# A change to a kernel

A Trainium2 kernel in Tile. Each change is traced through the code before it is run; then its result is given, and at the end why.

## The inputs

From the reference program:

~~~python
D_MODEL = 1024
BATCH = 1
SEQ = 256
DEPTH = 2
D_SSM = D_MODEL // 2
SSM_GROUP = 16
SSM_GROUPS = D_SSM // SSM_GROUP
SSM_STATE = 64
DT_MIN = 1e-3
DT_MAX = 1e-1
D_ATTN = D_MODEL - D_SSM
HEAD_DIM = 64
N_HEADS = D_ATTN // HEAD_DIM
MOBA_BLOCK = 256
MOBA_TOPK = 3
Q_CHUNK = 32
REL_BUCKETS = 32
REL_MAX_DIST = 128
CONV_WIDTH = 31
D_CONV = D_MODEL
FFN_HIDDEN = 2816
FFN_CONV_WIDTH = 3
N_EVEN = (DEPTH + 1) // 2
N_ODD = DEPTH // 2
EPS = 1e-6
_first_inputs = first_inputs
_narrow_inputs = first_inputs
GRID_W = 64
CTX_LEN = 256
N_MIXERS = 2
N_MLA = (DEPTH + 1) // 2
N_HYENA = DEPTH // 2
MLA_HEADS = 16
QK_NOPE = 64
QK_ROPE = 32
QK_DIM = QK_NOPE + QK_ROPE
V_HEAD = 64
Q_LORA = 512
KV_LORA = 256
ROPE_THETA = 10000.0
Q_BLOCK = 128
HY_BANDS = 16
HY_POS_DIM = 1 + 2 * HY_BANDS
HY_FILTER_HIDDEN = 64
HY_DECAY_SLOW = math.log(100.0) / 1.5
HY_DECAY_FAST = math.log(100.0) / 0.3
HY_FILTER_INIT = 0.02
D_FF = 2816
F32 = jnp.float32
_drawn_inputs = setup_inputs
def setup_inputs(seed=0):
    out = dict(first_inputs(seed))
    for name, value in second_inputs(seed + 1).items():
        if name != "x":
            out[name + "_2"] = value
    return out
def setup_inputs(seed=0):
    import zlib
    import numpy as np
    out = dict(_drawn_inputs(seed))
    spreads = {}
    factors = {'ctx_2': 8.0,
     'c_ctx_2': 8.0,
     'mod_b_2': 8.0,
     'norm_mix_g_2': 8.0,
     'norm_ffn_g_2': 22.964,
     'mla_w_dq_2': 8.0,
     'mla_g_q_2': 8.0,
     'mla_w_uq_2': 8.0,
     'mla_w_dkv_2': 6.514,
     'mla_g_kv_2': 8.0,
     'mla_w_uk_2': 8.0,
     'mla_w_uv_2': 6.418,
     'mla_w_o_2': 6.906,
     'hy_b_in_2': 8.0,
     'hy_conv_b_2': 8.0,
     'hy_f_b1_2': 4.041,
     'hy_f_freq1_2': 8.0,
     'hy_f_b2_2': 3.249,
     'hy_f_freq2_2': 8.0,
     'hy_decay_2': 4.539,
     'hy_b_out_2': 64.0,
     'ffn_conv_b_2': 61.019}
    for name, (base, spread) in spreads.items():
        noise = np.random.default_rng([zlib.crc32(name.encode()), seed]).standard_normal(out[name].shape)
        drawn = base * np.exp(spread * noise) if base else spread * noise
        out[name] = jnp.asarray(drawn.astype(out[name].dtype))
    for name, factor in factors.items():
        out[name] = (out[name] * factor).astype(out[name].dtype)
    return out
~~~

## The kernel

This version passes the check below. Parts that the changes do not touch are left out, as marked.

~~~python
import itertools
import math
from contextlib import ExitStack, contextmanager, nullcontext
from functools import partial
import numpy as np
import concourse.bass as bass
import concourse.tile as tile
from concourse import mybir
F32 = mybir.dt.float32
F32R = mybir.dt.float32r
I32 = mybir.dt.int32
AF = mybir.ActivationFunctionType
# ... lines 13 to 15 left out
P = 128
# ... lines 17 to 22 left out
TWO_PI = 2.0 * math.pi
# ... lines 24 to 38 left out
def constants():
# ... lines 40 to 46 left out
    ang = 2 * np.pi * (((2 * f[:, None] + 1) * t[None, :]) % 1024) / 1024
    c["hy_fre"], c["hy_fim"] = kt(np.cos(ang)), kt(np.sin(ang))
    ang = 2 * np.pi * (((2 * f[:, None] + 1) * (2 * t[None, :128] + 1)) % 2048) / 2048
# ... lines 50 to 54 left out
    ang = 2 * np.pi * (((2 * f[:, None] + 1) * (2 * t[None, :] + 1)) % 1024) / 1024
    cosm, sinm = np.cos(ang), np.sin(ang)
    f, n = np.arange(32), np.arange(32)
    ang = 2 * np.pi * (((2 * f[:, None] + 1) * (2 * n[None, :] + 1)) % 256) / 256
# ... lines 59 to 65 left out
    for n in (256, 64):
        ang = 2 * np.pi * (((2 * np.arange(n // 2)[:, None] + 1) * tau[None, :]) % (2 * n)) / (2 * n)
# ... lines 68 to 72 left out
    wpos = (2.0 * math.pi * np.arange(T, dtype=f32) / T).astype(f32)
# ... lines 74 to 86 left out
    cs, sn = np.cos(an).astype(np.float64).T, np.sin(an).astype(np.float64).T
# ... lines 88 to 121 left out
def pack(inp):
# ... lines 123 to 140 left out
    for nm in ("ssm_a_re", "ssm_a_im"):
        add(nm, i[nm][0].reshape(16, 2, 64).transpose(1, 2, 0).reshape(P, 16))
    ld = np.broadcast_to(i["ssm_log_dt"][0].reshape(16, 2, 1), (16, 2, 64))
    add("ssm_log_dt", ld.transpose(1, 2, 0).reshape(P, 16))
    for nm in ("ssm_b_re", "ssm_b_im"):
        add(nm, i[nm][0].reshape(16, 2, 64, 16).transpose(1, 2, 0, 3).reshape(P, 256))
    for nm in ("ssm_c_re", "ssm_c_im"):
        add(nm, i[nm][0].reshape(16, 2, 16, 64).transpose(1, 3, 0, 2).reshape(P, 256))
# ... lines 149 to 160 left out
    for nm in ("cm_b_in", "cm_dw_b", "cm_ln_g", "cm_ln_b", "cm_b_out"):
        add(nm, col(i[nm][0]))
# ... lines 163 to 181 left out
    for j, nm in enumerate(("hy_f_b1_2", "hy_f_freq1_2", "hy_f_b2_2", "hy_f_freq2_2")):
        h64[:64, j] = h64[64:, j] = i[nm][0]
# ... lines 184 to 236 left out
class Front:
    late, blocks = 5, 12
    def __init__(self, net, x, layer, gain, sh):
        self.net, self.x, self.layer, self.gain, self.sh = net, x, layer, gain, sh
        self.n, self.rest, self.held, self.r = 0, [], [], None
    def chunk(self, k):
# ... lines 243 to 246 left out
        if k == self.late:
# ... lines 248 to 251 left out
            s2 = self.sh[:, :, None].to_broadcast([P, DC, 2])
            net.split(self.zh[:, :, T:], self.zl[:, :, T:], s2)
        for k in ks:
            x, zh, zl = self.x[:, k, :], self.zh[:, k, :T], self.zl[:, k, :T]
            nc.scalar.activation(zh, x, AF.Copy, scale=self.g[:, k : k + 1])
            nc.vector.scalar_tensor_tensor(zl, x, self.g[:, k : k + 1], zh.bitcast(F32), op0=ALU.mult, op1=ALU.subtract)
# ... lines 258 to 269 left out
    def block(self, ps, wh, wl, evac):
# ... lines 271 to 274 left out
        if self.n == 0 or self.n == self.spread:
            with net.tc.issue_after(net.last.ins):
                r = next(self.stats)
# ... lines 278 to 285 left out
        for ps, evac in self.held:
# ... lines 287 to 292 left out
        self.held = []
        ks, self.rest = self.rest[:1], self.rest[1:]
        if ks:
            net.scaled(self.x, ks, self.r, self.g, self.sh, self.hi, self.lo)
class Net:
# ... lines 298 to 309 left out
        self.per = e(tc.tile_pool(name="per", bufs=1, reuse_waits="tile"))
        self.raw = e(tc.tile_pool(name="raw", bufs=5, reuse_waits="tile"))
        self.raws = [(self.raw, "raw")]
        self.mraw = e(tc.tile_pool(name="mraw", bufs=3, reuse_waits="tile"))
        self.hip = e(tc.tile_pool(name="hip", bufs=3, reuse_waits="tile"))
        self.lop = e(tc.tile_pool(name="lop", bufs=3, reuse_waits="tile"))
        self.tmp = e(tc.tile_pool(name="tmp", bufs=3, reuse_waits="tile"))
        self.ps = e(tc.tile_pool(name="ps", bufs=1, reuse_waits="tile", space=bass.MemoryType.PSUM))
        self.dram = e(tc.tile_pool(name="dram", bufs=1, reuse_waits="tile", space=bass.MemoryType.DRAM))
    def parall(self, name):
        t, w = next((t, w) for t, w in zip((self.p0, self.p1, self.p2), self.where) if name in w)
# ... lines 321 to 324 left out
    def banks(self, **rings):
        with self.tc.tile_pool(name="bk", bufs=1, reuse_waits="tile", space=bass.MemoryType.PSUM) as p:
            self.bk = p, rings
            yield
# ... lines 329 to 335 left out
        return self.ps.tile([P, 512], F32, name="sx", tag="sx", bufs=1)
    def t(self, shape, ring, bufs=None, dt=F32, pool=None):
        bufs = bufs or {"e": 4, "n": 5}.get(ring, 3)
# ... lines 339 to 342 left out
    def split(self, hi, lo, src):
        nc = self.nc
        nc.scalar.activation(hi, src, AF.Copy)
        return nc.vector.tensor_tensor(lo, src, hi.bitcast(F32), op=ALU.subtract)
# ... lines 347 to 349 left out
            return self.raw.tile([P, 1024], F32, name="raw")
# ... lines 351 to 353 left out
    def wsplit(self, src):
        nc = self.nc
        _, k, m = src.shape
        raw = self.room()
        nc.sync.dma_start(raw[:, : k * m].rearrange("p (k m) -> p k m", m=m), src)
        hi = self.hip.tile([P, 1024], F32R, name="hi")
# ... lines 360 to 406 left out
    def reduce_arg(self, out, x, shape, name, pool):
# ... lines 408 to 410 left out
        nc.vector.tensor_scalar(k, k, MAGIC, None, op0=ALU.subtract)
# ... lines 412 to 414 left out
        nc.vector.tensor_scalar(out, out, math.pi, -math.pi, op0=ALU.min, op1=ALU.max)
    def row(self, j):
        c = self.per.tile([P, D], F32, name="crow")
        self.nc.sync.dma_start(c, self.d["c_rows"][j : j + 1, :].to_broadcast([P, D]))
        self.nc.scalar.activation(c, c, AF.Silu)
        return c
    def dotted_with(self, layer, a, b, row, out):
        nc = self.nc
        for u in range(a, b):
            w = self.mraw.tile([P, D], F32, name="mraw")
# ... lines 425 to 429 left out
            yield
    def vectors(self, names):
        cs = self.per.tile([P, DC, 43], F32, name="cs")
        self.nc.vector.memset(cs, 0.0)
        for j, nm in enumerate(names):
            self.nc.scalar.activation(cs[:, :, 11 + 12 * j], self.parall(nm), AF.Silu)
        return cs
    def modulation(self, layer, blocks, cs, outs):
# ... lines 438 to 443 left out
        def product(g, wt, src, last=False):
            nc.tensor.matmul(acc[g * 32 : g * 32 + 32, :], wt, src, start=(g not in begun), stop=last)
            begun.add(g)
        n = 0
        for b in blocks:
            for k0 in range(0, 8, 2):
# ... lines 450 to 457 left out
                if k0 % 4 and n < 8 * len(blocks):
                    yield
# ... lines 460 to 466 left out
        for j, out in enumerate(outs):
# ... lines 468 to 472 left out
        yield
# ... lines 474 to 479 left out
    def dot(self):
        if next(self.dots[0][1], self) is self:
# ... lines 482 to 484 left out
    def step(self):
        if next(self.pending[0][1], self) is self:
# ... lines 487 to 500 left out
    def fill(self, n, after=None):
# ... lines 502 to 509 left out
    def behind(self, steps):
        with self.tc.issue_after(self.last.ins):
            return next(steps, steps) is not steps
# ... lines 513 to 517 left out
    def sums(self, st, c0, sq):
        for t in range(2):
            for i, q in enumerate(sq):
# ... lines 521 to 523 left out
    def rsqrt(self, v, n=2):
        nc = self.nc
        y, u = (self.t([P, n], nm + (str(n) if n > 2 else "")) for nm in ("ny", "nu"))
# ... lines 527 to 533 left out
    def spread(self, r, y):
        for t in range(2):
            self.nc.tensor.matmul(r[:, t * P : (t + 1) * P], y[:, t : t + 1].to_broadcast([P, P]), self.ident,
                                  start=True, stop=True)
    def stats(self, sq, dim):
# ... lines 539 to 543 left out
        yield last
        r = self.sx()
        self.spread(r, y)
        yield r[:, :T]
    def rstd(self, sq, dim, before=0, behind=0):
        steps = self.stats(sq, dim)
        self.fill(before, self.last)
        self.fill(behind, next(steps))
        return next(steps)
    def stats2(self, sq, sq2, r1):
# ... lines 554 to 563 left out
        yield None
# ... lines 565 to 568 left out
        yield r[:, :T]
    def sumsq(self, sq, src, k, n, scale=1.0, pool=None):
# ... lines 571 to 573 left out
        nc.scalar.activation(s, src, AF.Square, scale=scale)
# ... lines 575 to 580 left out
    def scaled(self, x, n, r, g, sh, hi, lo):
        nc = self.nc
        for k in range(n) if isinstance(n, int) else n:
            t = self.t([P, T], "n")
            nc.vector.scalar_tensor_tensor(t, x[:, k, :], g[:, k : k + 1], r, op0=ALU.mult, op1=ALU.mult)
            if sh is None:
                last = self.split(hi[:, k, :], lo[:, k, :], t)
            else:
                nc.scalar.activation(hi[:, k, :], t, AF.Identity, bias=sh[:, k : k + 1])
                last = nc.vector.scalar_tensor_tensor(lo[:, k, :], t, sh[:, k : k + 1], hi[:, k, :].bitcast(F32),
                                                      op0=ALU.add, op1=ALU.subtract)
        return last
    def operand(self):
        return (self.per.tile([P, DC, T], F32R, name="hh"), self.per.tile([P, DC, T], F32R, name="hl"))
    def norm(self, x, sq, g, sh, fill, r=None):
        if r is None:
            r = self.rstd(sq, D, *fill)
        hi, lo = self.operand()
        self.scaled(x, DC, r, g, sh, hi, lo)
# ... lines 600 to 618 left out
    def taps(self, z, w, j, b, src, offs):
        nc = self.nc
        nc.scalar.activation(z, src, AF.Identity, bias=b[:, j : j + 1], scale=w[0][:, j : j + 1])
        for k, o in enumerate(offs[1:], 1):
            a, s = (slice(-o, T), slice(0, T + o)) if o < 0 else (slice(0, T - o), slice(o, T))
            nc.vector.scalar_tensor_tensor(z[:, a], src[:, s], w[k][:, j : j + 1], z[:, a], op0=ALU.mult, op1=ALU.add)
    @contextmanager
    def more(self, bufs):
        with self.tc.tile_pool(name="raw2", bufs=bufs, reuse_waits="tile") as p:
            self.raws.append((p, "raw2"))
            self.hold = 5
            yield
            self.raws.pop()
    def down(self, w, hi, lo, evac, every=1.0, then=None):
# ... lines 633 to 639 left out
    def ffn1(self, l, x, hi, lo, g2, sq, sq2=None, pool=None, mid=None, front=None, at={}, then=None):
        nc, d = self.nc, self.d
        with self.tc.tile_pool(name=f"ffn{l}", bufs=1, reuse_waits="tile") as fp:
# ... lines 643 to 663 left out
    def ffn2(self, l, x, hi, lo, g2, sq, mid, front=None):
        nc, d = self.nc, self.d
        with self.tc.tile_pool(name=f"ffn{l + 2}", bufs=1, reuse_waits="tile") as fp:
# ... lines 667 to 686 left out
    def softmax_t(self, s, nk, pth, ptl, qt, pool):
# ... lines 688 to 690 left out
        p = s if pool is None else self.t([P, nk], f"sp{nk}", 2, pool=pool)
# ... lines 692 to 697 left out
        for k in range(nk // P):
            nc.tensor.transpose(tr[:, k * P : (k + 1) * P], p[:, k * P : (k + 1) * P], self.ident)
        v = tr[:, :nk].rearrange("p (k q) -> p k q", q=P)
        self.split(pth[:, : nk // P, qt * P : (qt + 1) * P], ptl[:, : nk // P, qt * P : (qt + 1) * P], v)
    def ssm_params(self, sp, spt):
        nc, d, dram = self.nc, self.d, self.dram
        G = 16
        v = nc.vector
        S = [P, G]
        def small(name):
            return spt.tile(S, F32, name=name)
        are, aim = self.parall("ssm_a_re"), self.parall("ssm_a_im")
# ... lines 710 to 712 left out
        v.tensor_tensor(lr, are, dt, op=ALU.mult)
# ... lines 714 to 716 left out
        sn, cs, ab = small("s_sn"), small("s_cs"), small("s_ab")
        nc.scalar.activation(sn, th, AF.Sin)
        v.scalar_tensor_tensor(ab, th, -1.0, th, op0=ALU.mult, op1=ALU.max)
        v.tensor_scalar(ab, ab, -1.0, math.pi / 2, op0=ALU.mult, op1=ALU.add)
        nc.scalar.activation(cs, ab, AF.Sin)
        pr = sp.tile([P, 14, G], F32, name="pr")
        pi = sp.tile([P, 14, G], F32, name="pi")
        v.memset(pr[:, 0, :], 1.0)
        v.memset(pi[:, 0, :], 0.0)
        v.tensor_tensor(pr[:, 1, :], mag, cs, op=ALU.mult)
        v.tensor_tensor(pi[:, 1, :], mag, sn, op=ALU.mult)
        def cmul(o, n, a, b):
            t1 = self.t([P, 4, G], "s_t1", 1, pool=spt)[:, :n, :]
            br_, bi_ = (q[:, b : b + 1, :].to_broadcast([P, n, G]) for q in (pr, pi))
            ar_, ai_ = pr[:, a : a + n, :], pi[:, a : a + n, :]
            v.tensor_tensor(pr[:, o : o + n, :], ar_, br_, op=ALU.mult)
            v.tensor_tensor(t1, ai_, bi_, op=ALU.mult)
            v.tensor_tensor(pr[:, o : o + n, :], pr[:, o : o + n, :], t1, op=ALU.subtract)
            v.tensor_tensor(pi[:, o : o + n, :], ar_, bi_, op=ALU.mult)
            v.tensor_tensor(t1, ai_, br_, op=ALU.mult)
            v.tensor_tensor(pi[:, o : o + n, :], pi[:, o : o + n, :], t1, op=ALU.add)
# ... lines 738 to 745 left out
        v.tensor_scalar(nr, pr[:, 1, :], 1.0, None, op0=ALU.subtract)
        v.tensor_tensor(den, are, are, op=ALU.mult)
# ... lines 748 to 750 left out
        v.tensor_tensor(cr, nr, are, op=ALU.mult)
        v.tensor_tensor(t, pi[:, 1, :], aim, op=ALU.mult)
        v.tensor_tensor(cr, cr, t, op=ALU.add)
        v.tensor_tensor(cr, cr, den, op=ALU.mult)
        v.tensor_tensor(ci, pi[:, 1, :], are, op=ALU.mult)
        v.tensor_tensor(t, nr, aim, op=ALU.mult)
        v.tensor_tensor(ci, ci, t, op=ALU.subtract)
# ... lines 758 to 760 left out
        bbr = spt.tile([P, G, 32], F32, name="bbr")
        bbi = spt.tile([P, G, 32], F32, name="bbi")
        nc.gpsimd.memset(bbr, 0.0)
        nc.gpsimd.memset(bbi, 0.0)
        bc = lambda a: a[:, :, None].to_broadcast([P, G, 16])
        t2 = self.t([P, G, 16], "s_t2", 1, pool=spt)
        v.tensor_tensor(bbr[:, :, :16], bc(cr), bre, op=ALU.mult)
        v.tensor_tensor(t2, bc(ci), bim, op=ALU.mult)
        v.tensor_tensor(bbr[:, :, :16], bbr[:, :, :16], t2, op=ALU.subtract)
        v.tensor_tensor(bbi[:, :, :16], bc(cr), bim, op=ALU.mult)
        v.tensor_tensor(t2, bc(ci), bre, op=ALU.mult)
        v.tensor_tensor(bbi[:, :, :16], bbi[:, :, :16], t2, op=ALU.add)
        prr = spt.tile([P, 8, G], F32, name="prr")
        pir = spt.tile([P, 8, G], F32, name="pir")
        for k in range(8):
            nc.scalar.activation(prr[:, k, :], pr[:, 7 - k, :], AF.Copy)
            nc.scalar.activation(pir[:, k, :], pi[:, 7 - k, :], AF.Copy)
        qr = sp.tile([P, G, 9, 16], F32, name="qr")
        qi = sp.tile([P, G, 9, 16], F32, name="qi")
        def outer(o1, o2, n, pr, pi, yr, yi, sign, g0):
            gs = slice(g0, g0 + 4)
            sh = [P, 4, n, 16]
            pw = lambda q: q[:, 0:n, gs].rearrange("p n g -> p g n")[:, :, :, None].to_broadcast(sh)
            vv = lambda q: q[:, gs, None, :16].to_broadcast(sh)
            x = self.t([P, 4, 9, 16], "stt", 1, pool=spt)[:, :, :n, :]
            v.tensor_tensor(o1, pw(pr), vv(yr), op=ALU.mult)
            v.tensor_tensor(x, pw(pi), vv(yi), op=ALU.mult)
            v.tensor_tensor(o1, o1, x, op=ALU.subtract)
            v.tensor_tensor(o2, pw(pr), vv(yi), op=ALU.mult)
            v.tensor_tensor(x, pw(pi), vv(yr), op=ALU.mult)
            if sign > 0:
                v.tensor_tensor(o2, o2, x, op=ALU.add)
            else:
                v.scalar_tensor_tensor(o2, o2, -1.0, x, op0=ALU.mult, op1=ALU.subtract)
        tt_ = sp.tile([P, G, 2, 2, 64], F32, name="tt_")
        for g0 in range(0, G, 4):
            yield
            t1 = [self.t([P, 4, 8, 16], f"st1{n}", 2, pool=spt) for n in range(2)]
            outer(t1[0], t1[1], 8, prr, pir, bbr, bbi, 1, g0)
            for n in range(2):
                tr = self.ring("s")
                for g in range(4):
                    nc.tensor.transpose(tr[:, g * P : (g + 1) * P], t1[n][:, g].rearrange("p r h -> p (r h)"), self.ident)
                nc.scalar.activation(tt_[:, g0 : g0 + 4, :, n, :], tr.rearrange("p (g a m) -> p g a m", g=4, a=2), AF.Copy)
        for g0 in range(0, G, 4):
            yield
            outer(qr[:, g0 : g0 + 4], qi[:, g0 : g0 + 4], 9, pr, pi, cre, cim, -1, g0)
        yield
        kt = spt.tile([P, 8, P], F32, name="ktab")
        for par in range(2):
            ps = self.ring("s")
            r = slice(par * 64, par * 64 + 64)
            for s in range(4):
                for q in range(4):
                    gp = 4 * s + q
                    o = ps[q * 32 : q * 32 + 32, s * P : (s + 1) * P]
                    for n, (bb, qq) in enumerate(((bbr, qr), (bbi, qi))):
                        nc.tensor.matmul(o, bb[r, gp, :], qq[r, gp, 0:8, :].rearrange("p r h -> p (r h)"),
                                         start=(n == 0), stop=(n == 1), tile_position=(par * 64, q * 32))
            nc.scalar.activation(kt[:, 4 * par : 4 * par + 4, :].rearrange("p s m -> p (s m)"), ps, AF.Copy)
        dk = spt.tile([P, 8, 16], F32, name="dk")
        i16 = spt.tile([P, 16], F32, name="i16")
        nc.sync.dma_start(i16, d["k_i16"])
        v.tensor_tensor(dk, i16[:, None, :].to_broadcast([P, 8, 16]),
                        self.parall("ssm_dk")[:, :, None].to_broadcast([P, 8, 16]), op=ALU.mult)
        v.tensor_tensor(kt[:, :, 0:16], kt[:, :, 0:16], dk, op=ALU.add)
        kd = dram.tile([8, 4, 16, P], F32, name="kd")
        for q in range(4):
            nc.gpsimd.dma_start(kd[:, q, :, :].rearrange("s h m -> h s m"), kt[q * 32 : q * 32 + 16, :, :])
        kmat = sp.tile([P, 32, P], F32, name="kmat")
        nc.gpsimd.memset(kmat, 0.0)
        for j in range(8):
            nc.gpsimd.dma_start(kmat[j * 16 : j * 16 + 16, :, j * 16 :],
                              kd.rearrange("s q h m -> h (s q) m")[:, :, : (8 - j) * 16])
        self.ssm_t = dict(pr=pr, pi=pi, qr=qr, qi=qi, tt=tt_, kmat=kmat)
        yield
    def ssm_blocks(self, sp, ut):
        nc, v = self.nc, self.nc.vector
        us = sp.tile([P, 8, 8, 16], F32, name="us")
        for j0 in range(0, 8, 4):
            ps = self.ax()
            for j in range(4):
                for q in range(4):
                    nc.tensor.matmul(ps[q * 32 : q * 32 + 32, j * P : (j + 1) * P], ut[:, q, j0 + j :: 8], self.ident,
                                     start=True, stop=True)
            nc.scalar.activation(us[:, :, j0 : j0 + 4, :].rearrange("p s j h -> p j s h"),
                                 ps.rearrange("p (j s h) -> p j s h", j=4, s=8), AF.Copy)
        u2 = sp.tile([P, 8, 4, 32], F32, name="u2")
        for s0 in range(0, 8, 4):
            ps = self.ax()
            for s in range(4):
# ... lines 852 to 858 stand in the diff
        G = 16
        ug = lambda g: u2[:, g % 8, g // 8, :]
        wt = sp.tile([P, 2, 4, P], F32, name="wt", tag="ut")
        for par in range(2):
            ps = self.sx()
            for s in range(4):
                for q in range(4):
                    gp = 4 * s + q
                    nc.tensor.matmul(ps[q * 32 : q * 32 + 32, s * P : (s + 1) * P], ug(2 * gp + par),
                                     t["tt"][:, gp, par].rearrange("p n m -> p (n m)"), start=True, stop=True)
            nc.scalar.activation(wt[:, par].rearrange("p s m -> p (s m)"), ps, AF.Copy)
        X = sp.tile([P, 2, G, 33], F32, name="X")
        v.memset(X[:, :, :, 0:1], 0.0)
        for n in range(2):
            ps = self.sx()
            for par in range(2):
                for s in range(4):
# ... lines 876 to 894 stand in the diff
            s = 1 << k
# ... lines 896 to 901 stand in the diff
        t, X = self.ssm_t, self.ssm_x
        ug = lambda g: u2[:, g % 8, g // 8, :]
        ys = sp.tile([P, 8, 8, 16], F32, name="ys", tag="us")
        for par in range(2):
            ps = self.sx()
            r = slice(par * 64, par * 64 + 64)
            for s in range(4):
                for n in range(3):
                    for q in range(4):
                        gp = 4 * q + s
                        o = ps[q * 32 : q * 32 + 32, s * P : (s + 1) * P]
                        if n == 0:
                            nc.tensor.matmul(o, ug(2 * gp + par), t["kmat"][:, 16 * par + gp, :], start=True, stop=False)
                        else:
                            w = t["qr"] if n == 1 else t["qi"]
                            nc.tensor.matmul(o, X[r, n - 1, gp, 0:32], w[r, gp, 1:9, :].rearrange("p r h -> p (r h)"),
                                             start=False, stop=(n == 2), tile_position=(par * 64, q * 32))
            nc.scalar.activation(ys[:, :, par::2, :], ps.rearrange("p (s i h) -> p i s h", s=4, i=8), AF.Copy)
        y = sp.tile([P, 4, T], F32, name="y", tag="ut")
        yi = y.rearrange("p q (b i) -> p i q b", i=8)
        for i0 in range(0, 8, 4):
            tr = self.sx()
            for i in range(4):
                nc.tensor.transpose(tr[:, i * P : (i + 1) * P], ys[:, i0 + i].rearrange("p s h -> p (s h)"), self.ident)
            nc.scalar.activation(yi[:, i0 : i0 + 4], tr.rearrange("p (i q b) -> p i q b", i=4, q=4), AF.Copy)
        yc = sp.tile([P, 4, T], F32, name="yc", tag="u2")
        yhl = sp.tile([P, 2, 4, T], F32R, name="yhl", tag="kmat")
        yh, yl = yhl[:, 0], yhl[:, 1]
        for c in range(0, 4, 2):
            cc = slice(c, c + 2)
            q = yc[:, cc]
            nc.scalar.activation(q, y[:, cc], AF.Square)
            v.tensor_scalar(q, q, 0.044715, 1.0, op0=ALU.mult, op1=ALU.add)
            v.tensor_tensor(q, q, y[:, cc], op=ALU.mult)
            nc.scalar.activation(q, q, AF.Tanh, scale=math.sqrt(2.0 / math.pi))
            v.scalar_tensor_tensor(q, q, 1.0, y[:, cc], op0=ALU.add, op1=ALU.mult)
            self.split(yh[:, cc], yl[:, cc], q)
        return yc, yh, yl
    def layer_ab(self, x, hi, lo, g1, sq, sp, u2, vals, front):
        nc, d = self.nc, self.d
        v = nc.vector
        with self.tc.tile_pool(name="ab", bufs=1, reuse_waits="tile") as ap, self.banks(mm=2, s=2, ax=1, o=1):
            big = sp.tile([P, 12 * T], F32R, name="at", tag="tt_")
            at = big[:, : 8 * T].rearrange("p (i c t) -> p i c t", i=2, c=4)
            side = [big[:, o * T : o * T + T] for o in range(8, 12)]
            gb = ap.tile([P, 4], F32, name="gb")
            v.tensor_scalar(gb, self.parall("glu_b"), 0.5, None, op0=ALU.mult)
            def qk(c):
                o = [[side[2 * m + i] if c % 2 else self.t([P, T], f"qk{m}{i}", 1, F32R, ap) for i in range(2)] for m in range(2)]
                turned = lambda a: a.rearrange("p (t q) -> p t q", q=P)[:, :, ::-1]
                def evac(m, acc):
                    if m < 8:
                        self.split(*(turned(a) for a in o[0]), acc.rearrange("p (t q) -> p t q", q=P))
                    else:
# ... lines 956 to 965 stand in the diff
                    with self.tc.issue_after(self.last.ins):
                        yc, yh, yl = self.ssm_out(sp, ap, u2)
            ch, cl = self.operand()
            def evac_glu(m, acc):
                th = self.t([P, T], "e")
                nc.scalar.activation(th, acc, AF.Tanh, scale=0.25, bias=gb[:, m : m + 1])
                y = self.t([P, T], "e")
                v.scalar_tensor_tensor(y, th, 1.0, yc[:, m, :], op0=ALU.add, op1=ALU.mult)
                nc.scalar.activation(ch[:, m, :], y, AF.Copy, scale=0.25)
                v.scalar_tensor_tensor(cl[:, m, :], y, 0.25, ch[:, m, :].bitcast(F32), op0=ALU.mult, op1=ALU.subtract)
            self.linear(d["glu_w"], range(4), yh, yl, evac_glu)
            self.need(0)
            part = lambda a, i: lambda k: a[:, k, :] if k < 4 else at[:, i, k - 4, :]
            self.down(d["ab_out"], part(ch, 0), part(cl, 1), self.residual(x, g1, sq, front=front))
    def moba_heads(self, c, qk, vals, at, ap):
        nc = self.nc
        v = nc.vector
        tiles = ((0, P), (P, T))
        bias = [self.bias_rows(2 * c + e, ap) for e in range(2)]
        s = [self.ring("s") for _ in range(2)]
        for qt, (c0, nk) in enumerate(tiles):
            for i, (a, b) in enumerate(((0, 0), (1, 0), (0, 1))):
                for e in range(2):
                    r = slice(e * 64, e * 64 + 64)
                    nc.tensor.matmul(s[e][:, c0 : c0 + nk], qk[0][a][r, qt * P : qt * P + P], qk[1][b][r, :nk],
                                     start=(i == 0), stop=(i == 2))
        pt = []
        for e in range(2):
            sb = self.t([P, 384], "ssb", 3, pool=ap)
            m, sm, ri = (self.t([P, 2], n, 4) for n in ("smax2", "ssum2", "sinv2"))
            for qt, (c0, nk) in enumerate(tiles):
                v.scalar_tensor_tensor(sb[:, c0 : c0 + nk], s[e][:, c0 : c0 + nk], 0.125, bias[e][:, T - nk :],
                                       op0=ALU.mult, op1=ALU.add)
                v.tensor_reduce(m[:, qt : qt + 1], sb[:, c0 : c0 + nk], axis=AX.X, op=ALU.max, negate=True)
                nc.scalar.activation(sb[:, c0 : c0 + nk], sb[:, c0 : c0 + nk], AF.Exp, bias=m[:, qt : qt + 1],
                                     accum_out=sm[:, qt : qt + 1])
            v.reciprocal(ri, sm)
            for qt, (c0, nk) in enumerate(tiles):
                v.tensor_scalar(sb[:, c0 : c0 + nk], sb[:, c0 : c0 + nk], ri[:, qt : qt + 1], None, op0=ALU.mult)
            tr = self.ax()
            for k in range(3):
                nc.tensor.transpose(tr[:, k * P : (k + 1) * P], sb[:, k * P : (k + 1) * P], self.ident)
            p = self.t([P, 384], "pt", 2, pool=ap)
            nc.scalar.activation(p.rearrange("p (k q) -> p k q", q=P)[:, :, ::-1],
                                 tr[:, :384].rearrange("p (k q) -> p k q", q=P), AF.Copy)
            pt.append(p)
        o = self.ring("o")[:, :T]
        for kt, qs, ps in ((0, slice(0, T), slice(0, T)), (1, slice(P, T), slice(T, 384))):
            for e in range(2):
                nc.tensor.matmul(o[e * 64 : e * 64 + 64, qs], vals[:, kt, c * P + e * 64 : c * P + e * 64 + 64], pt[e][:, ps],
                                 start=(kt == 0), stop=(kt == 1))
        self.split(at[:, 0, c, :], at[:, 1, c, :], o)
    def bias_table(self, bp):
        nc, d = self.nc, self.d
        oh = bp.tile([33, 384], F32, name="oh")
        rb = bp.tile([33, 8], F32, name="rb")
        nc.sync.dma_start(oh, d["k_bucket"])
        nc.sync.dma_start(rb, d["relb"])
        ps = self.sx()
        nc.tensor.matmul(ps[:8, :384], rb, oh, start=True, stop=True)
        ln = bp.tile([8, 384], F32, name="ln")
        nc.scalar.activation(ln, ps[:8, :384], AF.Copy)
        self.bd = self.dram.tile([8, 384], F32, name="bd")
        nc.scalar.dma_start(self.bd, ln)
    def bias_rows(self, h, pool):
        t = self.t([P, T], "bias", 3, pool=pool)
        src = self.bd[h]
        ap = bass.AP(tensor=src.tensor, offset=src.offset, ap=[[1, P], [1, T]])
        self.nc.scalar.dma_start(t, ap)
        return t
    def turn_pairs(self, out, j, a, pool):
        nc, v = self.nc, self.nc.vector
        eo = self.t([P, T], "eo", 2, pool=pool)
        v.tensor_tensor(eo[:, :P], a[:, :P], a[:, : P - 1 : -1], op=ALU.add)
        v.tensor_tensor(eo[:, P:], a[:, :P], a[:, : P - 1 : -1], op=ALU.subtract)
        tr = self.ax()
        for t in range(2):
            nc.tensor.transpose(tr[:, t * P : (t + 1) * P], eo[:, t * P : (t + 1) * P], self.ident)
        nc.scalar.activation(out[:, :, j * P : (j + 1) * P], tr[:, :T].rearrange("p (t c) -> p t c", c=P), AF.Copy)
    def cm_filter(self, cp):
# ... lines 1046 to 1056 left out
        yield
# ... lines 1058 to 1064 left out
        yield cf, cg, H
    def layer_cm(self, x, hi, lo, g1, sq, cmf, front):
        nc, d = self.nc, self.d
        v = nc.vector
        with self.tc.tile_pool(name="cm", bufs=1, reuse_waits="tile") as cp:
            cf, cg, H = cmf
            db, db2, bm = (cp.tile([P, n], F32, name=nm) for nm, n in (("cmdb", 8), ("cmdb2", 8), ("cmbm", 1)))
# ... lines 1072 to 1074 left out
            v.tensor_scalar(db, self.parall("cm_dw_b"), bm, None, op0=ALU.subtract)
# ... lines 1076 to 1081 left out
            def pair(j):
# ... lines 1083 to 1085 left out
                def val(m, acc):
# ... lines 1087 to 1091 left out
                    v.tensor_tensor(au[:32, cc], at[:32, 0, cc], at[:32, 1, cc], op=ALU.subtract)
# ... lines 1093 to 1099 left out
            for n, (a, b) in enumerate(parts):
                s = slice(a, b)
                vr, vi, vs = (self.mm()[:, : b - a] for _ in range(3))
                for i, (q, x_) in enumerate(((vr, at[:, 1, s]), (vi, at[:, 0, s]), (vs, au[:, s]))):
                    last = nc.tensor.matmul(q, cf[:, i, :], x_, start=True, stop=True)
                for i, p, q, sign in ((0, vr, vi, -1.0), (1, vi, vr, 1.0)):
                    t1 = self.t([P, 512], "dt", 3, pool=cp)[:, : b - a]
                    v.tensor_tensor(Y[:, i, s], H[:, 0, s], p, op=ALU.mult)
                    v.tensor_tensor(t1, H[:, 1, s], q, op=ALU.mult)
                    v.scalar_tensor_tensor(Y[:, i, s], t1, sign, Y[:, i, s], op0=ALU.mult, op1=ALU.add,
# ... lines 1110 to 1125 left out
            for j in range(8):
# ... lines 1127 to 1135 left out
                v.scalar_tensor_tensor(z[:, j, : P - 1 : -1], ps[:, P:T], db2[:, j : j + 1], od, op0=ALU.add, op1=ALU.subtract)
# ... lines 1137 to 1146 left out
    def kv_latent(self, hi, lo, ckh, ckl, pe, half, kv, pool=None, acc=None):
# ... lines 1148 to 1157 left out
        yield
        stats = self.stats(sq, 256)
        next(stats)
        yield
        self.scaled(kv, 2, next(stats), self.parall("g_kv"), None, ckh[:, :, s], ckl[:, :, s])
        yield
    def ctx_operand(self, cxp, ch, cl, modc):
# ... lines 1165 to 1167 left out
        sh = modc[:, 0:8]
# ... lines 1169 to 1173 left out
        yield
# ... lines 1175 to 1179 left out
        yield
        with self.tc.issue_after(self.last.ins):
            r = next(stats)
        for k in range(DC):
            t = self.t([P, T], "n2", pool=cxp)
            nc.vector.scalar_tensor_tensor(t, cx[k], g[:, k : k + 1], r, op0=ALU.mult, op1=ALU.mult)
            nc.scalar.activation(ch[:, k, :], t, AF.Identity, bias=sh[:, k : k + 1])
            nc.vector.scalar_tensor_tensor(cl[:, k, :], t, sh[:, k : k + 1], ch[:, k, :].bitcast(F32),
                                           op0=ALU.add, op1=ALU.subtract)
        yield
    def layer_mla(self, x, hi, lo, g1, sq, ckh, ckl, pe, final, front):
        nc, d = self.nc, self.d
        v = nc.vector
        with self.tc.tile_pool(name="mla", bufs=1, reuse_waits="tile") as mp:
            turn = itertools.cycle(("mm", "s"))
            both = lambda: self.ring(next(turn))
# ... lines 1196 to 1202 left out
            next(latent)
# ... lines 1204 to 1227 left out
            with self.tc.issue_after(self.last.ins):
                r = next(qst)
# ... lines 1230 to 1251 left out
            def scores(j, qq):
                out = []
                for i in range(2):
                    k = (2 * j + i) % 4
                    for qt in range(2):
# ... lines 1257 to 1261 left out
                        p = self.t([P, 512], "sp", 4, pool=mp)
# ... lines 1263 to 1312 left out
    def hy_filters(self, fp, hp, H):
# ... lines 1314 to 1336 left out
        nc.sync.dma_start(dec, d["hy_decay"].to_broadcast([P, D]))
        v.scalar_tensor_tensor(dec, dec, -1.0, dec, op0=ALU.mult, op1=ALU.max)
        fre, fim = (hp.tile([P, 2, T], F32, name=nm) for nm in ("fre", "fim"))
        nc.sync.dma_start(fre, d["k_hy_fre"])
        nc.sync.dma_start(fim, d["k_hy_fim"])
        yield
        cur, w = z, w1
        for n in range(2):
# ... lines 1345 to 1352 left out
            yield
        net = b
        for t in range(2):
            win = fp.tile([P, D], F32, name="win")
            nc.scalar.activation(win, dec, AF.Exp, scale=tt[:, t : t + 1])
            for n in range(2):
                s = slice(n * 512, n * 512 + 512)
                pf, pb = self.ax(), self.ax()
                for i, q in enumerate((pf, pb)):
# ... lines 1362 to 1368 left out
                v.tensor_tensor(hd[:, t, s], f, b, op=ALU.subtract)
                if t == 0:
                    v.tensor_tensor(hs[:1, 0, s], hs[:1, 0, s], skip[:, s], op=ALU.add)
                yield
        for n in range(2):
            s = slice(n * 512, n * 512 + 512)
            for i, (m, m0, src) in enumerate(((fre, 0, hs), (fre, P, hs), (fim, 0, hd), (fim, P, hd))):
                ps = self.ax()
                for k in range(2):
                    nc.tensor.matmul(ps, m[:, k, m0 : m0 + P], src[:, k, s], start=(k == 0), stop=(k == 1))
                nc.scalar.activation(H[:, i, s], ps, AF.Copy)
                yield
    def layer_hy(self, x, hi, lo, g1, sq, hyp, H, front):
        nc, d = self.nc, self.d
        v = nc.vector
        with self.tc.tile_pool(name="hy", bufs=1, reuse_waits="tile") as hp:
# ... lines 1385 to 1394 left out
            def conv(dst, j, acc):
                z = self.t([P, T], "e")
                nc.scalar.activation(z, acc, AF.Identity, bias=self.par("hy_b_in", j))
                self.taps(dst, w, j, cb, z, (0, -1, 1))
# ... lines 1399 to 1414 left out
            hx = hyf.enter_context(self.tc.tile_pool(name="hx", bufs=1, reuse_waits="tile"))
            x1 = hx.tile([P, 8, T], F32, name="x1")
            Y = hyp.tile([P, 4, D], F32, name="Y", tag="hsd")
            def part(n, f):
# ... lines 1419 to 1423 left out
                for q, a, b, op in ((f, pa, pb, ALU.add), (2 + f, pb, pa, ALU.subtract)):
                    t1 = self.t([P, 512], "dt", 3, pool=hx)
                    v.tensor_tensor(Y[:, q, s], hr, a, op=ALU.mult)
                    v.tensor_tensor(t1, hi_, b, op=ALU.mult)
                    v.tensor_tensor(Y[:, q, s], Y[:, q, s], t1, op=op)
# ... lines 1429 to 1434 left out
            for j in range(8):
# ... lines 1436 to 1444 left out
                v.tensor_tensor(y[:, : P - 1 : -1], pa, od, op=ALU.subtract)
# ... lines 1446 to 1450 left out
    def run(self, out):
        nc, d, per = self.nc, self.d, self.per
# ... lines 1453 to 1458 left out
        cs = self.vectors(("c",))
# ... lines 1460 to 1465 left out
        with self.tc.tile_pool(name="sp", bufs=1, reuse_waits="tile") as sp:
            ut = sp.tile([P, 4, T], F32, name="ut")
            with self.tc.tile_pool(name="spt", bufs=1, reuse_waits="tile") as spt, self.banks(mm=4, ax=1, s=1):
# ... lines 1469 to 1477 left out
                params = self.ssm_params(sp, spt)
                next(params)
                with self.tc.issue_after(self.chain.ins):
                    next(params)
                hi, lo = self.operand()
                g = per.tile([P, DC], F32, name="a00")
                with self.tc.manual_schedule(engines={nc.sync.engine}):
                    for half in range(2):
# ... lines 1486 to 1499 left out
                        with self.tc.issue_after(last.ins):
                            for _ in range((2, 1)[half]):
                                next(params)
                for m in range(4):
                    nc.scalar.activation(ut[:, m, :], acc[m][:, :T], AF.Copy)
                u2 = self.ssm_blocks(sp, ut)
                self.bias_table(spt)
                vals = sp.tile([P, 2, 512], F32, name="vals")
# ... lines 1508 to 1525 left out
            self.layer_ab(x, hi, lo, six(0, 2), sq, sp, u2, vals, f)
# ... lines 1527 to 1539 left out
        def mid():
            self.need(2)
            with self.tc.issue_after(self.last.ins):
                cmf.extend(next(cm))
        self.ffn1(0, x, f, None, six(0, 5), sq, mid=mid, front=f2, at={8: lambda: next(cm)})
# ... lines 1545 to 1559 left out
        with self.tc.tile_pool(name="lat", bufs=1, reuse_waits="tile") as lat:
# ... lines 1561 to 1568 left out
            with self.tc.tile_pool(name="cx", bufs=1, reuse_waits="tile") as cxp:
# ... lines 1570 to 1572 left out
                def context():
# ... lines 1574 to 1577 left out
                    next(latent)
# ... lines 1579 to 1584 left out
                with self.more(4):
                    self.ffn1(1, x, f, None, six(1, 5), sq, sq2, lat, context, f2, {j: lambda: next(ctx) for j in (15, 17, 18)}, latent)
# ... lines 1587 to 1609 left out
        with self.tc.tile_pool(name="hyH", bufs=1, reuse_waits="tile") as hyp:
# ... lines 1611 to 1628 left out
        for k in range(0, DC, 2):
            c = o[:, k : k + 2, :]
            v.tensor_tensor(c, c, r[:, None, :].to_broadcast([P, 2, T]), op=ALU.mult)
# ... lines 1632 to 1647 left out
~~~

## The check

Each version is built for the chip and then run in the instruction-level simulator with its race detector on. The run must end, and the outputs must be finite and agree with the reference within bounds. A version can fail by a data race, a semaphore race, a deadlock, NaN or inf, wrong values, a read of memory that it has not written, or a refusal by the build. The simulator fills memory that was never written with NaN and refuses most reads of bytes that still belong to an earlier tile. Tile gives a tile its slot at its first write; tiles of one tag take their slots in the order in which the code first writes them, while other ready work may be reordered; a deadlock over slots is found when the kernel is built. The race detector takes semaphore waits and drains, with what follows from them, as order. Queue order serves between TensorE's matmuls and transposes, except in the row-tile case below; on another engine it does not order a compute instruction's write after an earlier compute instruction's read, whatever the distance. It also counts as data races, when nothing orders them, two engines on one PSUM bank and 32-partition quadrant, reads included; two matmuls from different row tiles of one tiling mode into one bank and quadrant; and two Pool instructions in which different Q7 cores both read or both write the same 16 partitions, the cores being counted from each operand's start partition. A wait on an engine's compute instruction covers its earlier compute instructions. Most reads of SBUF or PSUM bytes last written under another tensor's name are refused, padding included.

## Change 1, to the kernel above

~~~diff
--- before.py
+++ after.py
@@ -852,7 +852,7 @@
                 nc.tensor.transpose(ps[:, s * P : (s + 1) * P], us[:, s0 + s].rearrange("p j h -> p (j h)"), self.ident)
             nc.scalar.activation(u2[:, s0 : s0 + 4].rearrange("p s q b -> p (s q b)"), ps, AF.Copy)
         return u2
-    def ssm(self, sp, u2):
+    def ssm(self, sp, ap, u2):
         nc, d, dram = self.nc, self.d, self.dram
         v = nc.vector
         t = self.ssm_t
@@ -876,19 +876,21 @@
                     nc.tensor.matmul(ps[par * 64 : par * 64 + 64, s * P : (s + 1) * P],
                                      wt[:, par, s, n * 64 : n * 64 + 64], self.ident, start=True, stop=True)
             nc.scalar.activation(X[:, n, :, 1:], ps.rearrange("p (g b) -> p g b", b=32), AF.Copy)
-        tx = sp.tile([P, 2, 2, G, 8, 3], F32, name="tx", tag="tt_")
+        tx = [sp.tile([P, 1024], F32, name=f"tx{n}", tag=t) for n, t in enumerate(("us", "ut"))]
+        tx = [[a[:, i * 384 : i * 384 + 384].rearrange("p (g m k) -> p g m k", g=G, k=3) for i in range(2)] for a in tx]
         X4 = X[:, :, :, 1:].rearrange("p n g (m i) -> p n g m i", i=4)
         def step(dst, src, k0, nk):
             _, _, _, nm, _ = dst.shape
             sh = [P, G, nm, nk]
             pw = lambda q: q[:, k0 : k0 + nk, :].rearrange("p k g -> p g k")[:, :, None, :]
-            t1, t2 = tx[:, 0, :, :, :nm, :nk], tx[:, 1, :, :, :nm, :nk]
-            for n in range(2):
-                v.tensor_tensor(t1[:, n], src[:, n].to_broadcast(sh), pw(t["pr"]).to_broadcast(sh), op=ALU.mult)
-                v.tensor_tensor(t2[:, n], src[:, 1 - n].to_broadcast(sh), pw(t["pi"]).to_broadcast(sh), op=ALU.mult)
-            for n in range(2):
-                v.tensor_tensor(dst[:, n], dst[:, n], t1[:, n], op=ALU.add)
-                v.tensor_tensor(dst[:, n], dst[:, n], t2[:, n], op=ALU.subtract if n == 0 else ALU.add)
+            for n, e in enumerate((v, nc.gpsimd)):
+                t1, t2 = (a[:, :, :nm, :nk] for a in tx[n])
+                e.tensor_tensor(t1, src[:, n].to_broadcast(sh), pw(t["pr"]).to_broadcast(sh), op=ALU.mult)
+                e.tensor_tensor(t2, src[:, 1 - n].to_broadcast(sh), pw(t["pi"]).to_broadcast(sh), op=ALU.mult)
+                e.tensor_tensor(t1, t1, t2, op=ALU.subtract if n == 0 else ALU.add)
+            for n, e in enumerate((v, nc.gpsimd)):
+                e.tensor_tensor(dst[:, n], dst[:, n], tx[n][0][:, :, :nm, :nk], op=ALU.add)
+        yield
         for i in range(1, 4):
             step(X4[:, :, :, :, i : i + 1], X4[:, :, :, :, i - 1 : i], 8, 1)
         for k in range(3):
@@ -896,6 +898,7 @@
             step(X4[:, :, :, s:, 3:4], X4[:, :, :, : 8 - s, 3:4], 11 + k, 1)
         step(X4[:, :, :, 1:, 0:3], X4[:, :, :, :7, 3:4], 8, 3)
         self.ssm_x = X
+        yield
     def ssm_out(self, sp, ap, u2):
         nc, dram = self.nc, self.dram
         v = nc.vector
@@ -956,10 +959,13 @@
                         self.split(*o[1], acc)
                 self.linear(d["ab_in"], [4 + c, 8 + c], hi, lo, evac)
                 return o
-            self.ssm(sp, u2)
+            states = self.ssm(sp, ap, u2)
+            next(states)
             cur = qk(0)
             for c in range(4):
                 nxt = qk(c + 1) if c < 3 else None
+                if c == 0:
+                    next(states)
                 self.moba_heads(c, cur, vals, at, ap)
                 cur = nxt
                 if c == 1:
~~~

### Trace

1. The diff, hunk by hunk.
   - `ssm` gains a parameter `ap`.
   - `tx`, one tile `[P, 2, 2, G, 8, 3]` under tag `tt_`, becomes two `[P, 1024]` F32 tiles, `tx0` under tag `us` and `tx1` under tag `ut`, each cut into two 384-element views.
   - `step` gives n = 0 to VectorE and n = 1 to `nc.gpsimd`, and combines `t1` and `t2` before adding to `dst`.
   - Two `yield`s are added, so `ssm` becomes a generator.
   - `layer_ab` calls `next(states)` once before `qk(0)` and once at c == 0 after `qk(1)`.

2. Python names. `for n, t in enumerate(("us", "ut"))` sits inside a list comprehension. Does it overwrite `t = self.ssm_t`? A comprehension has its own scope, so `t["pr"]` in `step` still finds the dictionary. The second line's `a` and `i` are likewise local. Inside `step`, `t1, t2 = (a[:, :, :nm, :nk] for a in tx[n])` unpacks exactly two views. `ap` is unused and is defined by the `with` in `layer_ab`.

3. Generator flow. The first `next` runs to the `yield` before the loops: the `wt` matmuls, the memset of `X`, its fills and the `tile()` calls for `tx`. At c == 0, `nxt = qk(1)` runs, then the second `next` traces all steps, sets `self.ssm_x = X` and stops at the last `yield`. `ssm_out` reads `self.ssm_x` under `if c == 1:`, one trip later. A third `next` never happens, so there is no StopIteration.

4. View shapes. 384 = 16 · 8 · 3, so with g=16 and k=3 the rearrange gives m=8. Two views take 768 of the 1024 elements. First trip, i = 1: `dst` is `[P, 2, 16, 8, 1]`, nm = 8, nk = 1, and the views are cut to `[P, 16, 8, 1]`. Middle trip, k = 1: s = 2, `dst` is `X4[:, :, :, 2:, 3:4]`, nm = 6, `src` is m 0..5, power index 12. Last call: `dst` `[P, 2, 16, 7, 3]`, `src` `[P, 16, 7, 1]` broadcast to k = 3, powers 8..10. Power indices reach 13, within the 14 rows of `pr`. All shapes agree.

5. Slot chain of tag `us`. Writers in code order are `us` (ssm_blocks), `tx0` (first step), `ys` (ssm_out). All hold 1024 F32, so the slot does not grow. `us` is last read by the transposes into `u2`, done before `layer_ab` needs anything. `tx0` is last read by the last `dst` add, which does not depend on `ys`. No cycle forms.

6. Slot chain of tag `ut`. Order: `ut`, `wt`, `tx1`, `y`. `wt` is last read by the two rounds of matmuls that fill `X`. The first write to `tx1` is the Pool multiply, which needs `X` anyway, so its wait on `wt` is already implied. `y` is written from `ys` transposes after the states are finished. Does `tx1` wait on something behind it? It needs only `wt`'s reads, earlier on TensorE. Closed.

7. Tag `tt_` with `tx` gone. The order is now `tt_`, then `at`. `at` is first written through `side` in `qk(1)`, traced before the steps. Could that overwrite bytes the steps need? `tt` is read only by the `wt` matmuls, in the first part of the generator. The steps read `pr`, `pi` and `X`, none of which share this tag. The 16 KiB size set by `tt_` itself stays.

8. Arithmetic. For n = 0: t1 = src0·pr, t2 = src1·pi, t1 − t2, added to dst0. For n = 1: src1·pr + src0·pi, added to dst1. This is the same complex product as before; only the fp32 addition order differs.

9. Overlap of `dst` and `src`. With k = 0, `dst` is m 1..7 and `src` m 0..6. VectorE writes `dst[:, 0]` while Pool reads `src[:, 0]` for `t2`. Does the write get ahead? The multiplies of both halves are traced before either add, so the Vector add is a write after Pool's read of the same tile `X`, and Tile records that dependency and emits a semaphore across engines. Symmetrically, Pool's write of `dst[:, 1]` follows VectorE's read of `src[:, 1]`. The next step's reads of both halves are read-after-write pairs, also recorded. Nothing is inside a critical section or a manual schedule in these lines.

10. Pool neighbours. Pool reads `t1` it has just written, and overwrites `t1` in the next step after reading it. The Trainium skill warns that the Q7 cores are not held together between instructions. Here every operand spans 128 partitions from partition 0, so each core touches only its own 16, and no different core shares a partition. Same-engine hazards are still tile accesses that Tile tracks. The earlier Pool memsets also start at partition 0.

11. Operand legality on Pool. `X`, `pr`, `pi` and `tx1` are all SBUF F32; the Trainium skill says GpSimd cannot touch PSUM, and none of these is PSUM. mult, add and subtract in fp32 with three free dims and step-0 broadcasts fit a two-tensor instruction. VectorE's two inputs all start in quadrant 0, so no cross-quadrant hold arises. Sharing the port pair with VectorE costs time only.

12. Bytes never written. Each `t1` and `t2` slice read has the same `:nm, :nk` cut as the write just before it, under the names `tx0` or `tx1`. The untouched 256 tail elements are never read. `ys` is filled by `par::2` for both parities, and `y` by both `i0` halves, before they are read.

13. Order against `moba_heads`. Steps go on VectorE and Pool after the `qk(1)` evacuations, which do not need `X`. Head 0 needs `cur`, bias rows and `vals`, not `X`. PSUM rings are untouched in the second part, because the steps use no `sx()`.

14. Weighing. No fault was found. The riskiest new access is the Vector write of `dst[:, 0]` against Pool's read of overlapping `src[:, 0]`; it is closed by tracing both halves' multiplies in the first loop before `e.tensor_tensor(dst[:, n], dst[:, n], ...)`, with Tile's cross-engine dependency on `X`. The remaining doubt is in unprinted lines. The forecast is that it should pass.

Verdict before the run: it passes the check (chance of passing: 88 in 100).

### Result

The version passed the check. It also gave the right result on a Trainium2 chip.

## Why change 1 passed

A near version deadlocked:

~~~text
DeadlockException: Deadlock detected!
Tile cs_5976 (needed by I-5977, InstMemset from kernel.py::433) is waiting for a slot of tag 'cs' (without tag= or offset=, a tile's tag is its name) of pool 'per' (bufs=1); all of that tag's slots are held by cs_85.
Tile crow_7934 (needed by I-7935, InstDMACopy from kernel.py::418) is waiting for a slot of tag 'crow' (without tag= or offset=, a tile's tag is its name) of pool 'per' (bufs=1); all of that tag's slots are held by crow_879.
Tile tx_955 (needed by I-1121, InstTensorTensor from kernel.py::887) is waiting for a slot of tag 'tt_' of pool 'sp' (bufs=1); all of that tag's slots are held by at_893.
[cut]
~~~

From that version to this one:

~~~diff
--- before.py
+++ after.py
@@ -877,5 +877,6 @@
                                      wt[:, par, s, n * 64 : n * 64 + 64], self.ident, start=True, stop=True)
             nc.scalar.activation(X[:, n, :, 1:], ps.rearrange("p (g b) -> p g b", b=32), AF.Copy)
-        tx = sp.tile([P, 2, 2, G, 8, 3], F32, name="tx", tag="tt_")
+        tx = [sp.tile([P, 1024], F32, name=f"tx{n}", tag=t) for n, t in enumerate(("us", "ut"))]
+        tx = [[a[:, i * 384 : i * 384 + 384].rearrange("p (g m k) -> p g m k", g=G, k=3) for i in range(2)] for a in tx]
         X4 = X[:, :, :, 1:].rearrange("p n g (m i) -> p n g m i", i=4)
         def step(dst, src, k0, nk):
@@ -884,10 +885,10 @@
             pw = lambda q: q[:, k0 : k0 + nk, :].rearrange("p k g -> p g k")[:, :, None, :]
             for n, e in enumerate((v, nc.gpsimd)):
-                t1, t2 = (tx[:, n, i, :, :nm, :nk] for i in range(2))
+                t1, t2 = (a[:, :, :nm, :nk] for a in tx[n])
                 e.tensor_tensor(t1, src[:, n].to_broadcast(sh), pw(t["pr"]).to_broadcast(sh), op=ALU.mult)
                 e.tensor_tensor(t2, src[:, 1 - n].to_broadcast(sh), pw(t["pi"]).to_broadcast(sh), op=ALU.mult)
                 e.tensor_tensor(t1, t1, t2, op=ALU.subtract if n == 0 else ALU.add)
             for n, e in enumerate((v, nc.gpsimd)):
-                e.tensor_tensor(dst[:, n], dst[:, n], tx[:, n, 0, :, :nm, :nk], op=ALU.add)
+                e.tensor_tensor(dst[:, n], dst[:, n], tx[n][0][:, :, :nm, :nk], op=ALU.add)
         yield
         for i in range(1, 4):
~~~

The place most likely to break is the slot that the scratch `tx` takes once the steps run late. `next(states)` at c == 0 comes after `qk(1)`, and for odd c `qk` writes `side`, a part of `big`, whose tag is `tt_`. So `at` is first written before the steps.

The near version still made `tx` with `tag="tt_"`. Its message says `tx_955` waits for a slot of `tt_` held by `at_893`. `at` is read as late as `self.down(d["ab_out"], ...)`, and that also needs `yc`, `yh`, `yl` from `ssm_out`, which reads the `X` that the steps finish: a cycle. The `cs` and `crow` lines in the message are likely work held up behind it.

Here `tx0` and `tx1` use `tag=t` from `("us", "ut")`. `us` is finished once `u2` is filled, `wt` once `X` is filled, and the next tenants `ys` and `y` are written in `ssm_out`, after the steps. The rule, tiles of a one-slot tag taking it in order of first write, comes from the check's text and the message.

Apart from their reads of `pr` and `pi`, the Vector and Pool halves meet only in `X`; in each step all multiplies are traced before the adds to `dst`, and Tile orders those accesses.

The trace in hindsight. Steps 5 to 7 decided it: `us` and `ut` are free by the first step and their next tenants come later, and `at` now takes `tt_` before the steps without harm. Step 7 asked only about overwritten bytes and did not spell out the cycle that a `tx` left in `tt_` would close, which the near version's message shows. Step 13's "PSUM rings are untouched in the second part" holds for the steps. The sizes recount: 16 · 8 · 3 = 384, two views fill 768 of 1024, and power rows end at 13 of 14. Step 9 rests on Tile's tracking; the pass settles that doubt for the simulator, and the chip run gave the right result.

To carry over. When a generator moves scratch writes later, list for each one-slot tag the order of first writes, and check that no tile now written earlier is held until work that needs the delayed scratch.
